# A change to a kernel

A Trainium2 kernel in raw Bass. Each change is traced through the code before it is run; then its result is given, and at the end why.

## The inputs

From the reference program:

~~~python
D_MODEL = 1024
BATCH = 1
SEQ = 512
DEPTH = 2
DEC_BATCH = 8
DEC_SEQ = 1
PAST_LEN = 1024
PAGE_SIZE = 128
ROPE_THETA = 10000.0
LN_EPS = 1e-5
NEG_INF = -1e30
ALPHA = (2 * DEPTH) ** 0.25
BETA = (8 * DEPTH) ** -0.25
N_EVEN = (DEPTH + 1) // 2
N_ODD = DEPTH // 2
WINDOW = 128
SWA_HEADS = 8
SWA_KV_HEADS = 2
SWA_HEAD_DIM = 64
SWA_GROUP = SWA_HEADS // SWA_KV_HEADS
RET_HEADS = 8
RET_DK = 64
RET_DV = 64
RET_CHUNK = 128
SWA_Q_W = SWA_HEADS * SWA_HEAD_DIM
SWA_KV_W = SWA_KV_HEADS * SWA_HEAD_DIM
RET_QK_W = RET_HEADS * RET_DK
RET_V_W = RET_HEADS * RET_DV
EVEN_SPLITS = (SWA_Q_W, SWA_KV_W, SWA_KV_W, RET_QK_W, RET_QK_W, RET_V_W, RET_V_W)
EVEN_IN_W = SWA_Q_W + 2 * SWA_KV_W + 2 * RET_QK_W + 2 * RET_V_W
EVEN_OUT_W = SWA_Q_W + RET_V_W
MLA_HEADS = 8
MLA_Q_RANK = 256
MLA_KV_RANK = 128
MLA_NOPE = 64
MLA_ROPE = 32
MLA_V = 64
MLA_IN_W = MLA_Q_RANK + MLA_KV_RANK + MLA_ROPE
MLA_ROW_W = MLA_KV_RANK + MLA_ROPE
Q_BLOCK = 128
N_MEM = 256
MEM_HEADS = 4
MOE_TOP_K = 2
~~~

The reference program's inputs, by name, type and shape:

~~~text
x_prompt: float32 [1, 512, 1024]
x_sample: float32 [8, 1, 1024]
mem_prompt: float32 [1, 256, 1024]
cache_swa_k: float32 [1, 8, 128, 2, 64]
cache_swa_v: float32 [1, 8, 128, 2, 64]
state_ret: float32 [1, 8, 8, 64, 64]
cache_mla: float32 [1, 80, 128, 160]
page_table: int32 [8, 8]
cache_mem_k: float32 [2, 8, 256, 4, 64]
cache_mem_v: float32 [2, 8, 256, 4, 64]
w_in_even: float32 [1, 1024, 2816]
swa_sink: float32 [1, 8]
ret_gn_g: float32 [1, 512]
ret_gn_b: float32 [1, 512]
w_out_even: float32 [1, 1024, 1024]
w_in_odd: float32 [1, 1024, 416]
mla_q_norm: float32 [1, 256]
mla_kv_norm: float32 [1, 128]
w_uq: float32 [1, 256, 768]
w_uk: float32 [1, 128, 8, 64]
w_uv: float32 [1, 128, 8, 64]
w_out_odd: float32 [1, 512, 1024]
w_mem_q: float32 [2, 1024, 256]
w_mem_k: float32 [2, 1024, 256]
w_mem_v: float32 [2, 1024, 256]
w_mem_o: float32 [2, 256, 1024]
moe_w_group: float32 [2, 1024, 4]
moe_b_group: float32 [2, 4]
moe_w_router: float32 [2, 1024, 16]
moe_b_router: float32 [2, 16]
moe_w_in: float32 [2, 16, 1024, 512]
moe_w_out: float32 [2, 16, 256, 1024]
ln_g: float32 [2, 3, 1024]
ln_b: float32 [2, 3, 1024]
~~~

## The kernel

This version passes the check below. Parts that the changes do not touch are left out, as marked.

~~~python
from contextlib import ExitStack
import numpy as np
import concourse.bass as bass
from concourse import mybir
F32 = mybir.dt.float32
I32 = mybir.dt.int32
U32 = mybir.dt.uint32
ALU = mybir.AluOpType
ACT = mybir.ActivationFunctionType
AX = mybir.AxisListType
P = 128
D = 1024
# ... lines 13 to 17 left out
NT = 5
# ... lines 19 to 108 left out
    before = np.arange(NE)[None, :] < np.arange(NE)[:, None]
# ... lines 110 to 121 left out
def sliding_steps(n):
    out = [("S", 0), ("S", 1), ("W", 0)]
    for i in range(n):
        out += [("T", i)] + ([("S", i + 2)] if i + 2 < n else []) + [("W", i + 1), ("O", i)]
# ... lines 126 to 129 left out
SWA_SAMPLE_ACT = [("kwT",), ("vr", 1), ("swS",), ("g", 0), ("swT",), ("g", 1), ("vgs",), ("raw",), ("swO",)]
RET_WEAVE = {("K", 0): [("memF", 0, 0), ("memF", 0, 1)], ("K", 1): [("mkv", 0, 0)], ("K", 2): [("mkv", 0, 1)], ("K", 3): [("mkT", 0)]}
def alone(i, t):
    return t == 2 and i % 3 == 1
def shared_before(i, t):
    return sum(not alone(n, t) for n in range(i))
def keys(text):
    return [tuple(int(w) if w.isdigit() else w for w in word.split(".")) for word in text.split()]
MEM_PE = [keys("""y.0 skT y.1 sU.0 sU.1 y.2 sU.2 sU.3 retG.3 x.0 x.1 sO x.2 sOt y.3 retG.4 mq.0 mq.1 S.0 x.3 mq.2 S.1 T.0 S.2
                  mq.3 O.0 T.1 S.3 T.2 y.4 kc.0 O.1 T.3 kc.1 O.2 x.4 mo.0 mq.4 mo.1 mqs mo.2 kc.2 ms kc.3 O.3 ms2 mo.3 mT xm.0 mO
                  xm.1 mOs xm.2 mo.4 lg.0 xm.3 lg.1 lg.2 xm.4 rt.0 rt.1 rt.2 lg.3 rt.4 rt.3"""),
          keys("""y.1 x.0 y.2 x.1 y.3 x.2 y.4 mq.0 mq.1 x.3 S.0 S.1 mq.2 mq.3 T.0 S.2 O.0 T.1 mo.0 T.2 x.4 O.1 O.2 mq.4 S.3
                  mo.1 mqs mo.2 kc.0 kc.1 T.3 kc.2 ms kc.3 O.3 ms2 mo.3 mT xm.0 mO xm.1 mOs xm.2 mo.4 lg.0 xm.3 lg.1 lg.2 xm.4 rt.0 rt.1
                  rt.2 lg.3 rt.4 rt.3""")]
MEM_DVE = [keys("""st.0 n.0 st.1 su.0 su.1 n.1 su.2 st.2 su.3 xa.0 n.2 xa.1 so ga.1 xa.2 qz g.4 ga.2 ga.0 st.3 n.3 mx.0 ga.3 sc.0
                   xa.3 mx.1 mx.2 sc.1 sc.2 mx.3 sc.3 st.4 n.4 xa.4 sm.0 sm.1 ga.4 sm.2 nm.0 nm.2 rm nm.1 rsc sm.3 xm.0 nm.3 xm.1
                   sm.4 hb nm.4 xm.3 xm.4"""),
           keys("""qz st.0 n.0 st.1 xa.0 n.1 ga.0 st.2 xa.1 n.2 ga.1 st.3 st.4 n.3 xa.2 n.4 ga.2 xa.3 mx.0 mx.1 ga.3 sc.0 sc.1
                   mx.2 sc.2 sm.0 xa.4 ga.4 nm.0 mx.3 sm.1 sc.3 sm.2 nm.1 nm.2 rm rsc sm.3 xm.0 nm.3 xm.1 sm.4 hb nm.4 xm.3 xm.4""")]
MEM_ACT = [keys("""kst qs tg.3 xa.0 xa.1 xa.2 tg.4 qm.0 qm.1 ex.0 qm.2 xa.3 tc.0 ex.1 ex.2 qm.3 oc.0 tc.1 ex.3 tc.2 kc.0 oc.1 tc.3
                   kc.1 oc.2 xa.4 qr qm.4 qw kc.2 kc.3 oc.3 rex mT mO xm.0 mOs xm.1 xm.2 lc.0 lc.1 lc.2 xm.3 xm.4 lc.3"""),
           keys("""xa.0 xa.1 qm.0 xa.2 qm.1 xa.3 ex.0 ex.1 qm.2 qm.3 tc.0 oc.0 ex.2 tc.1 tc.2 xa.4 oc.1 oc.2 qr ex.3 qm.4 qw kc.0
                   kc.1 tc.3 kc.2 kc.3 oc.3 rex mT mO xm.0 mOs xm.1 xm.2 lc.0 lc.1 lc.2 xm.3 xm.4 lc.3""")]
MEM_POOL = keys("""vm.0 vm.1 vm.2 vm.3 st.0 st.1 st.2 g.4 st.3 st.4 sm.0 sm.1 sm.2 sm.3 sm.4""")
def memory_job(l, name, *rest):
    norm_of = {"y": ("y", 3 * l), "x": ("xT", 3 * l), "mo": ("y", 3 * l + 1), "xm": ("xT", 3 * l + 1), "kc": ("kcT", l), "ms": ("msS", l),
               "S": ("memS", l), "T": ("memT", l), "O": ("memO", l), "mT": ("msT", l), "mO": ("msO", l)}
    if name in ("skT", "retG", "sU", "sO", "sOt"):
        return (name, *rest)
    if name == "rt":
        return (name, l)
    return (*norm_of.get(name, (name, l)), *rest)
# ... lines 162 to 167 stand in the diff
def first_block(e):
    return CAP * e // P
def last_block(e):
    return (CAP * e + CAP - 1) // P
def block_order():
    out = [("X", 0), ("H", 0), ("X", 1)]
    for b in range(BLOCKS_M):
        out += [("H", b + 1)] if b + 1 < BLOCKS_M else []
        out += [("T", b)]
        out += [("X", b + 2)] if b + 2 < BLOCKS_M else []
        out += [("Y", b)]
    return out
LATENT_ACT = keys("""xT.0 sq.1 sq.2 mkV xT.1 sq.3 oin.0 xT.2 oin.1 xT.3 sq.4 oinT.0 oin.2 xT.4 oinT.1 oin.3 oinT.2 oin.4 ukT oinT.3 oinT.4
                       """)
LATENT_PE = [("xT", 2, 0), ("oin", 0), ("xT", 2, 1), ("oi2", 0), ("xT", 2, 2), ("oin", 1), ("xT", 2, 3), ("oinT", 0), ("oin", 2), ("xT", 2, 4), ("oinT", 1),
             ("oin", 3), ("oinT", 2), ("oin", 4), ("ukT",), ("qn", 0), ("oinT", 3), ("kn", 0), ("oinT", 4), ("qn", 1)]
LATENT_JOBS = [key for key in LATENT_PE if key[0] != "oi2" and key not in (("qn", 0), ("oinT", 3), ("kn", 0), ("oinT", 4), ("qn", 1))]
LATENT_JOBS += [("oinT", 3), ("qn", 0), ("oinT", 4), ("kn", 0), ("qn", 1)]
LATENT_BLOCKS_PE = keys("""qrope.0 kn.1 qrT.0 qn.2 qrope.1 S.0 qn.3 S.1 vt.0 qrT.1 S.2 T.0 qrope.2 S.3 T.1 O.0 vt.1 S.4 T.2 O.1 S.5 T.3 O.2
                        qrope.3 qrT.2 S.6 T.4 O.3 S.7 T.5 O.4 qrope.4 qrT.3 S.8 T.6 O.5 ql qrT.4 S.9 T.7 O.6 S.10 T.8 O.7 S.11 T.9 O.8
                        S.12 T.10 O.9 S.13 T.11 O.10 S.14 T.12 O.11 S.15 T.13 O.12 T.14 O.13 T.15 O.14 O.15""")
LATENT_BLOCKS_ACT = keys("""qn.1 kn.1 qrT.0 exp.0 qn.3 exp.1 vt.0 qrT.1 pT.0 exp.2 pT.1 out.0 exp.3 vt.1 pT.2 exp.4 out.1 pT.3 exp.5 out.2
                         qrT.2 pT.4 exp.6 out.3 pT.5 exp.7 out.4 qrT.3 pT.6 exp.8 out.5 ql qrS pT.7 exp.9 out.6 pT.8 exp.10 out.7
                         pT.9 exp.11 out.8 pT.10 exp.12 out.9 pT.11 exp.13 out.10 pT.12 exp.14 out.11 pT.13 exp.15 out.12 pT.14 out.13
                         pT.15 out.14 out.15""")
LATENT_BLOCKS_DVE = keys("""kn.0 qn.0 rot.0 qn.2 rot.1 max.0 max.1 sc.0 sc.1 max.2 rot.2 max.3 sc.2 max.4 sc.3 max.5 sc.4 rot.3 max.6 sc.5
                         max.7 sc.6 rot.4 max.8 sc.7 max.9 sc.8 max.10 sc.9 max.11 sc.10 max.12 sc.11 max.13 sc.12 ga.0.0 max.14 sc.13 ga.0.1
                         max.15 sc.14 ga.1.0 sc.15 ga.1.1""")
LATENT_GROUPS = [slice(0, P), slice(P, 2 * P), slice(2 * P, 3 * P), slice(3 * P, 416)]
LATENT_ROWS = {2: [0], 3: [1], 4: [2, 3, 4]}
LAST_TILES = [4, 0, 1, 2, 3]
LAST_ADDS = [(4, 0), (0, 0), (1, 0), (4, 1), (0, 1), (2, 0), (1, 1), (3, 0), (2, 1), (3, 1)]
# ... lines 200 to 202 left out
def psum_jobs():
# ... lines 204 to 207 left out
    for step, i in sliding_steps(len(SWA_BLOCKS)):
        jobs += SWA_WEAVE[i] if step == "W" else [("swa" + step, i)]
    jobs += SWA_SAMPLE
    for n in range(4):
        jobs += [("retS", n), ("retK", n)] + RET_WEAVE.get(("K", n), [])
        jobs += [("retO", n), ("retU", n)] + RET_WEAVE.get(("U", n), [])
        if n:
            jobs += [("retG", n - 1)]
    for l in range(DEPTH):
        if l == 1:
            jobs += [("mkv", 1, 0), ("mkv", 1, 1)] + LATENT_JOBS
            jobs += [("mla" + key[0], key[1]) if key[0] in ("S", "T", "O") else key for key in LATENT_BLOCKS_PE]
# ... lines 220 to 230 left out
def decoder_step(nc, io, outs):
# ... lines 232 to 236 left out
    W = []
    def last_of(key):
        return max(((*key, t) for t in range(NT)), key=lambda k: J[k])
    def piece(name, src, shape, last):
        W.append((name, src, shape, last))
# ... lines 242 to 279 left out
    WI = {w[0]: n for n, w in enumerate(W)}
# ... lines 281 to 283 left out
    for n, (name, src, shape, last) in enumerate(W):
# ... lines 285 to 287 left out
        def free_from(q):
            released = order_of(W[held[q][-1]][3]) if q in held else -1
# ... lines 290 to 293 left out
        before = held.setdefault(slot, [])
# ... lines 295 to 298 left out
    with ExitStack() as ctx:
# ... lines 300 to 303 left out
        PS = ctx.enter_context(nc.psum_tensor("PS", [P, 4, 1024], F32))
# ... lines 305 to 369 left out
        S = part(4, 64)
# ... lines 371 to 499 left out
        def pair(key):
            return PS[:, J[key] % 4, :]
# ... lines 502 to 514 left out
        def wview(name):
            n = WI[name]
            shape, slot = W[n][2], PLACE[n][0]
# ... lines 518 to 549 left out
        ATT = [("swa", i, b) for i, b in enumerate(SWA_BLOCKS)]
# ... lines 551 to 556 left out
        BLOCKS = {"swa": SWA_BLOCKS, "mem0": MEM_BLOCKS, "mem1": MEM_BLOCKS, "mla": MLA_BLOCKS}
        def att_key(kind, step, i):
            return ("mem" + step, int(kind[3]), i) if kind.startswith("mem") else (kind + step, i)
        SCALE = {"swa": 0.125, "mem0": 0.125, "mem1": 0.125, "mla": 96.0 ** -0.5}
        block = ctx.enter_context(nc.Block())
        @block.sync
        def _(sp):
# ... lines 564 to 569 left out
            def released(n):
                last = W[n][3]
# ... lines 572 to 575 left out
            def load_piece(n):
                name, src, shape, last = W[n]
# ... lines 578 to 641 left out
            for n in range(len(W)):
                if W[n][0][0] == "mk":
                    full(sp, ("memT", 0, 3) if W[n][0][1] else ("swS",))
                    load(mem_tok[:, :, :], io["mem_prompt"][0].rearrange("(m p) d -> p m d", p=P), "mem_loaded")
                if W[n][0] == ("uk",):
# ... lines 647 to 653 left out
                if W[n][0][0] == "mo":
                    memory_cache(W[n][0][1])
                load_piece(n)
                if W[n][0] == ("uq",):
                    expert_rows(0)
            spilled_weights(1, len(W))
# ... lines 660 to 836 left out
                        pool.wait_ge(s["oin_ready"], t + 1)
                        dst = mla_p[0, 0, t * P:t * P + P] if t < 4 else mla_s[0].rearrange("b s r -> (b s) r")
                        pool.dma_start(dst, rows[0:ROWS[t], t, :]).then_inc(s["rows_out"], 16)
                    full(pool, ("oin", 4))
                    for b in range(SP_REQUESTS, DB):
                        request_pages(pool, b, "late_pages_in")
                    pool.wait_ge(s["x_ready"], NT * 2)
                    load_ln(3)
                    for key in MEM_DVE[1]:
                        if key[0] in ("st", "sm"):
                            steps[key[0]](*key[1:])
                dispatch(l)
                if l == 0:
                    for t in range(NT):
                        power(rms[0:ROWS[t], t % 2, 2:4])
                        if t == 0:
                            memory_out(1)
                    pool.wait_ge(s["stored"], 16 * n_stored[0])
                    pool.nop().then_inc(s["moe_done"], 1)
            pool.wait_ge(s["stored"], 16 * n_stored[0])
        @block.tensor
        def _(pe):
            def open_(key):
                n = J[key]
                if n >= 4:
                    pe.wait_ge(pair_free[n % 4], n // 4)
                return PS[:, n % 4, :]
            def close(mm, key):
                mm.then_inc(pair_full[J[key] % 4], 1)
            def unread_products(o, n, right=ident):
                for _ in range(n):
                    pe.matmul(o, ident[:, :], right[:, 0:o.shape[1]], start=True, stop=True)
            def transpose_x(i, t):
# ... lines 870 to 877 stand in the diff
                    mm = pe.transpose(o[:, chunk_cols(k, r)], by_k[:, k, :], ident[0:r, 0:r])
                close(mm, key)
            def group(q):
                return slice(GROUP * q, GROUP * q + GROUP)
            def quarter(q):
                return {"tile_position": (0, 96)} if q == 3 else {}
            def by_feature(key, lhs, rhs, nk, out_rows=slice(0, P), start=True, last=True):
                o = pair(key)
                for k in range(nk):
                    for h in range(2):
                        mm = pe.matmul(o[out_rows, 512 * h:512 * h + HALF], lhs(k), rhs(k)[:, HALF * h:HALF * h + HALF],
                                       start=(k == 0), stop=(k == nk - 1))
                return mm
            def attention_steps(kind, score, apply):
                blocks = BLOCKS[kind]
                base = A0[kind]
                def step_s(i):
                    key = att_key(kind, "S", i)
                    o = open_(key)
                    close(score(i, o, blocks[i]), key)
                def step_t(i):
                    key = att_key(kind, "T", i)
                    o = open_(key)
                    g, w = blocks[i][2:]
                    pe.wait_ge(s["probs_ready"], base + i + 1)
                    b = pbuf[:, (base + i) % 2, :].rearrange("p (g w) -> p g w", g=g)
                    for c in range(w // P):
                        for h in range(g):
                            col = (c * g + h) * P
                            mm = pe.transpose(o[:, col:col + P], b[:, h, c * P:c * P + P], ident[:, :])
                    close(mm, key)
                def step_o(i):
                    key = att_key(kind, "O", i)
                    o = open_(key)
                    taken(pe, att_key(kind, "T", i))
                    g, w = blocks[i][2:]
                    v = pT[:, (base + i) % 2, :].rearrange("p (c g q) -> p c g q", g=g, q=P)
# ... lines 915 to 921 stand in the diff
            for t in range(NT):
                transpose_x(-1, t)
            def memory_features(l, m):
                key = ("memF", l, m)
                o = open_(key)
                pe.wait_ge(s["mem_loaded"], 16 * (l + 1))
                by_k = mem_tok[:, m, :].rearrange("p (f k) -> p k f", k=KD)
                for k in range(KD):
                    mm = pe.transpose(o[:, k * P:k * P + P], by_k[:, k, :], ident[:, :])
                close(mm, key)
            def memory_keys_values(l, m, of=(0, 1)):
                key = ("mkv", l, m)
                o = pair(key)
                if 0 in of:
                    open_(key)
                    taken(pe, ("memF", l, 1))
                for c in of:
                    w = "kv"[c]
                    landed(pe, ("m" + w, l))
                    for k in range(KD):
                        mm = pe.matmul(o[:, 512 * c:512 * c + 256], memF[l][:, k, m * P:m * P + P],
                                       wview(("m" + w, l))[:, k, :], start=(k == 0), stop=(k == KD - 1))
                if 1 in of:
                    close(mm, key)
            def keys_back(l, o):
                for c in range(2):
                    for m in range(2):
                        mm = pe.transpose(o[:, c * 256 + m * P:c * 256 + m * P + P], mk[l][:, m, c * P:c * P + P], ident[:, :])
                return mm
            def memory_keys_back(l):
                key = ("mkT", l)
                o = open_(key)
# ... lines 954 to 987 left out
                    for k in range(KD):
                        for q in range(4):
                            mm = pe.matmul(o[32 * q:32 * q + 8, 0:256], xT[:, k, tile_cols(4)], wview(("ein", 7 + q))[:, k, :],
                                           start=(k == 0), stop=(k == KD - 1), **quarter(q))
                    close(mm, key)
                else:
                    name = ("ein", 7 + 2 * ("vr", "g").index(key[0]) + key[1])
                    tokens(key, name, range(4), slice(0, 256))
            key = ("kaTok",)
            o = open_(key)
            pe.wait_ge(s["rope_done"], 5)
            pe.wait_ge(s["keys_copied"], 1)
            for kv in range(2):
                pe.transpose(o[:, 64 * kv:64 * kv + 64], kaD[0:64, kv, 384:512], ident[0:64, 0:64])
                mm = pe.transpose(o[0:8, 128 + 64 * kv:192 + 64 * kv], kaD[0:64, kv, 512:520], ident[0:64, 0:64])
            close(mm, key)
            taken(pe, ("va",))
            def swa_score(i, o, blk):
                n, h0, g, w = blk
                k0 = max(n - 1, 0) * P
                o = o.rearrange("p (g w) -> p g w", g=g)
                for h in (0, 2, 1, 3):
                    b, c = 64 * (h % 2), (h0 + h) // 2
                    mm = pe.matmul(o[:, bank_pos(h), 0:w], qaT[b:b + 64, c, n * P:n * P + P],
                                   kaD[b:b + 64, h0 // 4, k0:k0 + w], start=True, stop=True)
                return mm
            def swa_apply(i, o, blk, v):
                n, h0, g, w = blk
                t0 = max(n - 1, 0)
                for b in range(2):
                    for c in range(w // P):
                        mm = pe.matmul(o[64 * b:64 * b + 64, 0:256], v_tok[:, t0 + c, 16 * h0:16 * h0 + 64],
# ... lines 1020 to 1025 stand in the diff
            attention("swa", swa_score, swa_apply, sliding_steps(len(SWA_BLOCKS)), between)
            pe.wait_ge(s["cache_in"], 16 * 2 * DB)
            pe.wait_ge(s["newk_in"], 16 * 16)
            def window_keys():
                key = ("kwT",)
                o = open_(key)
                for b in range(DB):
                    mm = pe.transpose(o[:, b * P:b * P + P], Kw[:, b, :], ident[:, :])
                close(mm, key)
            def window_scores():
                key = ("swS",)
                o = open_(key)
                taken(pe, ("kwT",))
                for b in range(DB):
                    q, i = b % 4, b // 4
                    mm = pe.matmul(o[32 * q:32 * q + 32, i * P:i * P + P], qw[:, b, :], pbuf[:, 0, b * P:b * P + P], start=True, stop=True,
                                   **quarter(q))
                close(mm, key)
            n_rows = [0]
            def window_probs_back():
                key = ("swT",)
                o = open_(key)
                n_rows[0] += 1
                pe.wait_ge(s["row_probs"], n_rows[0])
                for i in range(2):
                    mm = pe.transpose(o[:, i * P:i * P + P], sRw[:, i, :], ident[:, :])
                close(mm, key)
            def window_outputs():
                key = ("swO",)
                o = open_(key)
                taken(pe, ("swT",))
                for kv in range(2):
                    for b in range(DB):
# ... lines 1059 to 1065 left out
                if key[0] in steps:
                    steps[key[0]]()
                else:
                    project(key)
            pe.wait_ge(s["rope_done"], 13)
            taken(pe, ("vr", 1))
            def ret_gated(n):
                key = ("retG", n)
                o = open_(key)
                r = ROWS[n]
                if n == 2:
                    unread_products(o[:, 896:1024], 8)
                pe.wait_ge(s["gated_ready"], n + 1)
                for j in range(4):
                    mm = pe.transpose(o[:, j * r:j * r + r], o_t[0:r, n % 2, j * P:j * P + P], ident[0:r, 0:r])
                close(mm, key)
                if n == 3:
                    unread_products(o[:, 896:1024], 8)
            for n in range(4):
                cols = tile_cols(n)
                key = ("retS", n)
                o = open_(key)
                for h in (0, 2, 4, 6, 1, 3, 5, 7):
                    b, c = 64 * (h % 2), h // 2
                    k = 512 * (h % 2) + c * P
                    mm = pe.matmul(o[:, k:k + P], krT[b:b + 64, c, cols], qrT[b:b + 64, c, cols], start=True, stop=True)
                close(mm, key)
                key = ("retK", n)
                o = open_(key)
                for c in range(4):
                    mm = pe.transpose(o[:, c * P:c * P + P], krT[:, c, cols], ident[:, :])
                close(mm, key)
                for step in RET_WEAVE.get(("K", n), []):
# ... lines 1099 to 1104 stand in the diff
                    mm = pe.matmul(o[:, k:k + 64], retP[:, 4 * (h % 2) + h // 2, :], v_tok[:, n, 128 + 64 * h:192 + 64 * h],
                                   start=(h < 2), stop=(n == 0 and h > 5), skip_group_check=True)
                if n:
                    taken(pe, ("retU", n - 1))
                    pe.wait_ge(s["qd_ready"], n)
                    for h in range(8):
                        b, c = 64 * (h % 2), h // 2
                        k = 512 * (h % 2) + 64 * c
                        mm = pe.matmul(o[:, k:k + 64], qd[b:b + 64, c, :], S[b:b + 64, c, :],
                                       start=False, stop=(h > 5), skip_group_check=True)
                close(mm, key)
                key = ("retU", n)
                o = open_(key)
                taken(pe, ("retK", n))
                for c in range(4):
                    mm = pe.matmul(o[:, c * P:c * P + P], kd[:, c * P:c * P + P], v_tok[:, n, 128 + c * P:256 + c * P],
                                   start=True, stop=True)
                close(mm, key)
                for step in RET_WEAVE.get(("U", n), []):
                    memory_steps[step[0]](*step[1:])
                if n:
                    ret_gated(n - 1)
            def sample_keys():
                key = ("skT",)
                o = open_(key)
                for c in range(4):
                    mm = pe.matmul(o[32 * c:32 * c + 8, 0:P], krT[:, c, 512:520], ident[:, :], start=True, stop=True, **quarter(c))
                close(mm, key)
            def state_updates(j):
                if j % 2 == 0:
                    return
                pairs = [(i, open_(("sU", i))) for i in (j - 1, j)]
                taken(pe, ("skT",))
                pe.wait_ge(s["vm_ready"], j + 1)
                for h in range(2):
                    last = []
                    for i, o in pairs:
                        rows_ = slice(32 * i, 32 * i + 8)
                        last.append(pe.matmul(o[:, 512 * h:512 * h + 512], ks_tok[rows_, 0:P], vmk[rows_, 4 * h:4 * h + 4, :], start=True, stop=True,
                                              **({"tile_position": (96, 0)} if i == 3 else {})))
                for (i, o), mm in zip(pairs, last):
                    close(mm, ("sU", i))
# ... lines 1147 to 1152 stand in the diff
                    for q in range(4):
                        mm = pe.matmul(o[32 * q:32 * q + 32, 512 * i:512 * i + 256], q_state[:, 4 * i + q, :], Ss[:, 4 * i + q, :, :],
                                       start=True, stop=True, **quarter(q))
                close(mm, key)
# ... lines 1157 to 1162 stand in the diff
                        at_ = SAMPLE_OF + 8 * (2 * i + par)
                        mm = pe.matmul(o[0:8, 256 * par:256 * par + 256], small[:, at_:at_ + 8], o_state[:, i, :, :], start=(i == 0), stop=(i == 1))
                close(mm, key)
            def out_part(i, k, t):
                if i % 3 == 1:
                    return qmT[:, k, tile_cols(t)]
                if i or k >= 4:
                    return oT[:, k, tile_cols(t)]
                return o_swa[k // 2][:, k % 2, tile_cols(t)] if t < 4 else o_swa_s[:, k, :]
            def out_proj(i, t, pieces, last):
                taken(pe, last)
                key = ("y", i, t)
                o = open_(key)
                if t == NT - 1:
                    for n, name in enumerate(pieces):
                        landed(pe, name)
                        w = wview(name)
                        for k in range(2):
                            for q in range(4):
                                mm = pe.matmul(o[32 * q:32 * q + 8, 0:256], out_part(i, 2 * n + k, t), w[:, k, 256 * q:256 * q + 256],
                                               start=(n == 0 and k == 0), stop=(n == len(pieces) - 1 and k == 1), **quarter(q))
                    close(mm, key)
                    return
                for h in range(2):
                    for n, name in enumerate(pieces):
                        landed(pe, name)
                        w = wview(name)
                        for k in range(2):
                            mm = pe.matmul(o[0:ROWS[t], 512 * h:512 * h + 512], out_part(i, 2 * n + k, t),
                                           w[:, k, 512 * h:512 * h + 512], start=(n == 0 and k == 0),
                                           stop=(n == len(pieces) - 1 and k == 1))
                close(mm, key)
            retention_tail = {"skT": sample_keys, "retG": ret_gated, "sU": state_updates, "sO": state_output, "sOt": state_output_back}
            def memory_stage(l):
# ... lines 1197 to 1224 left out
                def score(i, o, blk):
# ... lines 1226 to 1233 left out
                def apply(i, o, blk, v):
# ... lines 1235 to 1267 left out
                    key = ("msT", l)
                    o = open_(key)
                    n_rows[0] += 1
                    pe.wait_ge(s["row_probs"], n_rows[0])
                    for bank in range(2):
                        for c in range(2):
                            col = (2 * bank + c) * P
                            mm = pe.transpose(o[:, col:col + P], sRm[:, bank, c * P:c * P + P], ident[:, :])
                    close(mm, key)
                def sample_outputs():
                    key = ("msO", l)
                    o = open_(key)
                    taken(pe, ("msT", l))
                    pe.wait_ge(s["vc_in"], 16 * DB * (l + 1))
                    for i in range(2):
                        for c in range(2):
                            for q in range(4):
                                mm = pe.matmul(o[32 * q:32 * q + 32, 256 * i:256 * i + 256], pTm[:, i, c, 32 * q:32 * q + 32], Vc[:, 4 * i + q, c, :],
                                               start=(c == 0), stop=(c == 1), **quarter(q))
                    mm.then_inc(s["outputs_full"], 1)
                def outputs_by_head():
                    key = ("msO", l)
                    pe.wait_ge(s["output_rows"], l + 1)
                    for i in range(2):
                        for h in range(4):
                            c0 = 512 + 8 * (h // 2) + 4 * i
                            mm = pe.matmul(pair(key)[64 * (h % 2):64 * (h % 2) + 64, c0:c0 + 4], sRm[:, i, 64 * h:64 * h + 64], ident[:, h:h + 97:32],
                                           start=True, stop=True)
                    close(mm, key)
                def memory_out(t):
                    out_proj(3 * l + 1, t, [("mo", l)], ("memO", l, t) if t < 4 else ("msO", l))
                def logits(t):
                    key = ("lg", l, t)
# ... lines 1301 to 1306 stand in the diff
                        mm = pe.matmul(o[32 * q:32 * q + 32, 0:ROWS[t]], wr[:, l, k, :], xT[:, k, tile_cols(t)],
                                       start=(k < 4), stop=(k >= 4), **quarter(q))
                    close(mm, key)
                def logits_back(t):
                    key = ("rt", l)
                    o = open_(key) if t == 0 else pair(key)
                    if t == NT - 1:
                        taken(pe, ("xT", 3 * l + 1, t))
# ... lines 1315 to 1320 stand in the diff
                        close(mm, key)
                steps = {**retention_tail, "y": project, "x": lambda t: transpose_x(3 * l, t), "mq": queries, "mqs": sample_queries,
                         **attention_steps(f"mem{l}", score, apply), "kc": cache_keys, "ms": lambda: sample_scores(0),
                         "ms2": lambda: sample_scores(1), "mT": probs_back, "mO": sample_outputs, "mOs": outputs_by_head, "mo": memory_out,
                         "xm": lambda t: transpose_x(3 * l + 1, t), "lg": logits, "rt": logits_back}
                for key in MEM_PE[l]:
                    steps[key[0]](*key[1:])
            def experts(l):
                key = ("rank", l)
                o = open_(key)
                routes = route.rearrange("p a n -> p (a n)")
                pe.wait_ge(s["route_in"], 16)
                pe.matmul(o[:, 0:NT * NE], route[:, 1, :], small[:, FIRST_SLOT:FIRST_SLOT + NT * NE], start=True, stop=False)
                unread_products(o[:, 768:1024], 2, routes)
                pe.wait_ge(s["picks_ready"], l + 1)
                new = picked[:, 4:, :].rearrange("p t e -> p (t e)")
                pe.matmul(o[:, 0:NT * NE], route[:, 0, :], new, start=False, stop=False)
                pe.wait_ge(s["so_far_ready"], l + 1)
                pe.matmul(o[:, 0:NT * NE], route[:, 1, :], so_far.rearrange("p t e -> p (t e)"), start=False, stop=True).then_inc(s["rank_ready"], 1)
# ... lines 1340 to 1346 stand in the diff
                        if v == 0 and n % NT == 0:
                            pe.wait_ge(s["places_ready"], 2 * l + n // NT + 1)
                        mm = pe.matmul(o[32 * q:32 * q + 32, 512 * v:512 * v + P], hot_block[:, v, n, :], hot_place[:, n, :],
                                       start=(n < 4), stop=(n >= 2 * NT - 4), **quarter(q))
                    mm.then_inc(s[signal], 1)
                def block_table(v):
# ... lines 1353 to 1362 stand in the diff
                    by_k = src.rearrange("p (f k) -> p k f", k=KD)
                    for k in range(KD):
                        mm = pe.transpose(o[:, k * P:k * P + P], by_k[:, k, :], ident[:, :])
                        if halfway and k == KD // 2 - 1:
                            mm.then_inc(halfway, 1)
                    return mm
                def hidden(o, w, xT_, halfway=None, second_half=None):
                    for k in range(KD):
                        if second_half and k == KD // 2:
                            step_x(1)
                            taken(pe, second_half)
                        for q in range(4):
                            mm = pe.matmul(o[group(q), 0:512], xT_[:, k, group(q)], w(q, k), start=(k == 0), stop=(k == KD - 1),
                                           **quarter(q))
                        if halfway and k == KD // 2 - 1:
                            mm.then_inc(halfway, 1)
                    return mm
                def units_to_features(o, a):
                    for c in range(2):
                        mm = pe.transpose(o[:, c * P:c * P + P], a[:, c * P:c * P + P], ident[:, :])
                    return mm
                def output(o, w, a, halfway=None):
                    for h in range(2):
                        if h and halfway:
                            mm.then_inc(halfway, 1)
                        for c in range(2):
                            for q in range(4):
                                mm = pe.matmul(o[group(q), 512 * h:512 * h + 512], a[:, c, group(q)], w(q)[:, c, 512 * h:512 * h + 512],
                                               start=(c == 0), stop=(c == 1), **quarter(q))
                    return mm
                def step_x(b):
                    key = ("moeX", l, b)
                    o = open_(key)
                    if b == 0:
                        unread_products(o[:, 768:1024], 3 if l else 4, routes)
# ... lines 1398 to 1502 left out
            def latent_attention():
# ... lines 1504 to 1511 left out
                def oin(t, halves_of_it=range(2)):
                    key = ("oin", t)
                    if halves_of_it[0] == 0:
                        o = open_(key)
                        if t == 0:
                            unread_products(o[:, 896:1024], 6)
# ... lines 1518 to 1602 left out
                def score(i, o, blk):
# ... lines 1604 to 1614 left out
                                       start=False, stop=True, **({"tile_position": (b, 0)} if b == 96 else {}))
                    return mm
                def apply(i, o, blk, v):
# ... lines 1618 to 1624 left out
                steps = {"qn": query_chunk, "qrope": q_rope, "qrT": q_rope_back, "kn": head_keys, "vt": head_values, "ql": sample_latents,
                         **attention_steps("mla", score, apply)}
# ... lines 1627 to 1636 left out
                wide = lambda r0: {"tile_position": (0, 96)} if r0 == 96 else {}
# ... lines 1638 to 1722 left out
        def score_view(kind, i):
            g, w = BLOCKS[kind][i][2:]
            return pair(att_key(kind, "S", i)).rearrange("p (g w) -> p g w", g=g)[:, :, 0:w]
# ... lines 1726 to 1739 left out
        def _(act):
# ... lines 1741 to 1826 left out
            def between(n):
# ... lines 1828 to 1834 left out
            def attention_steps(kind):
                base = A0[kind]
                blocks = BLOCKS[kind]
                def exps(i):
                    n = base + i
                    g = blocks[i][2]
                    act.wait_ge(s["negmax_ready"], n + 1)
                    if kind == "swa":
                        act.activation(sinke[:, n % 2, :], sinke[:, n % 2, :], ACT.Exp)
                    for h in range(g):
                        ins = act.activation(prob_view(kind, i)[:, h, :], score_view(kind, i)[:, h, :], ACT.Exp,
                                             bias=negmax[:, n % 2, h:h + 1], scale=SCALE[kind],
                                             accum_out=rowsum[:, n % 2, h:h + 1])
                    free(ins, att_key(kind, "S", i))
                def probs_turned(i):
                    cols = blocks[i][2] * blocks[i][3]
                    take(att_key(kind, "T", i), pT[:, (base + i) % 2, 0:cols], lambda o: o[:, 0:cols])
                def outputs(i):
                    n, h0, g, w = blocks[i]
                    if kind == "mla":
                        take(att_key(kind, "O", i), oT[:, h0 // 2, tile_cols(n)], lambda o: o[:, 0:P])
                    elif kind == "swa":
                        take(att_key(kind, "O", i), o_swa[h0 // 4][:, :, tile_cols(n)],
                             lambda o: o[:, 0:256].rearrange("p (c q) -> p c q", c=2))
                    else:
                        take(att_key(kind, "O", i), qmT[:, :, tile_cols(n)],
                             lambda o: o[:, 0:256].rearrange("p (c q) -> p c q", c=2))
                return exps, probs_turned, outputs
            def sliding_attention(between):
                exps, probs_turned, outputs = attention_steps("swa")
# ... lines 1865 to 1867 left out
                between(0)
                for i in range(n):
# ... lines 1870 to 1872 left out
                    between(i + 1)
# ... lines 1874 to 1884 left out
            sliding_attention(between)
# ... lines 1886 to 1909 left out
            for n in range(4):
                for at_ in ("K", "U"):
                    for key in RET_WEAVE.get((at_, n), []):
# ... lines 1913 to 1926 left out
            def memory_stage(l):
                exps, probs_turned, outputs = attention_steps(f"mem{l}")
# ... lines 1929 to 2035 left out
            def latent_attention():
# ... lines 2037 to 2092 left out
                exps, probs_turned, outputs = attention_steps("mla")
# ... lines 2094 to 2133 left out
        def _(dve):
# ... lines 2135 to 2171 left out
            def between(n):
# ... lines 2173 to 2177 left out
            def attention_steps(kind):
                base = A0[kind]
                blocks = BLOCKS[kind]
                def maxima(i):
                    n = base + i
                    m = n % 2
                    t, h0, g, w = blocks[i]
                    full(dve, att_key(kind, "S", i))
                    v = score_view(kind, i)
                    if kind == "swa":
                        link(dve.tensor_tensor(v, v, band[:, 256 - w:256].unsqueeze(1).to_broadcast([P, g, w]), ALU.add))
                    if kind == "mla":
                        d = v[:, :, w - P:w]
                        link(dve.tensor_tensor(d, d, band[:, P:256].unsqueeze(1).to_broadcast([P, g, P]), ALU.add))
                    link(dve.tensor_reduce(rowmax[:, m, 0:g], v, AX.X, ALU.max))
                    if kind == "swa":
                        sk = sinkb[:, h0:h0 + g]
                        link(dve.scalar_tensor_tensor(rowmax[:, m, 0:g], rowmax[:, m, 0:g], SCALE[kind], sk, ALU.mult, ALU.max))
                        dve.tensor_scalar(negmax[:, m, 0:g], rowmax[:, m, 0:g], -1.0, None, ALU.mult)
                        dve.tensor_tensor(sinke[:, m, 0:g], sk, rowmax[:, m, 0:g], ALU.subtract).then_inc(s["negmax_ready"], 1)
                    else:
                        dve.tensor_scalar(negmax[:, m, 0:g], rowmax[:, m, 0:g], -SCALE[kind], None, ALU.mult
                                          ).then_inc(s["negmax_ready"], 1)
                def scale(i):
                    m = (base + i) % 2
                    g = blocks[i][2]
                    taken(dve, att_key(kind, "S", i))
                    rsum = rowsum[:, m, 0:g]
                    if kind == "swa":
                        link(dve.tensor_tensor(rsum, rsum, sinke[:, m, 0:g], ALU.add))
                    link(dve.reciprocal(rsum, rsum))
                    for h in range(g):
                        v = prob_view(kind, i)[:, h, :]
                        ins = dve.tensor_scalar(v, v, rowsum[:, m, h:h + 1], None, ALU.mult)
                    ins.then_inc(s["probs_ready"], 1)
                return maxima, scale
            def sliding_attention(between):
                maxima, scale = attention_steps("swa")
# ... lines 2216 to 2220 left out
                between(0)
                for i in range(n):
# ... lines 2223 to 2225 left out
                    between(i + 1)
# ... lines 2227 to 2236 left out
            def window_rows_softmax():
# ... lines 2238 to 2241 left out
                link(dve.scalar_tensor_tensor(st[:, 0:2], st[:, 24:26], SCALE["swa"], sink, ALU.mult, ALU.max))
# ... lines 2243 to 2264 left out
            sliding_attention(between)
# ... lines 2266 to 2415 left out
            def memory_stage(l):
                maxima, scale = attention_steps(f"mem{l}")
# ... lines 2418 to 2613 left out
                    ins.then_inc(sem_["steps"], 1)
                    done[0] += 1
                    dve.wait_ge(sem_["steps"], done[0])
# ... lines 2617 to 2712 left out
            def latent_attention():
# ... lines 2714 to 2739 left out
                maxima, scale = attention_steps("mla")
# ... lines 2741 to 2771 left out
            def project_latents(t):
                if t == 2:
                    dve.wait_ge(s["odd_in"], 32)
                for n in LATENT_ROWS.get(t, []):
# ... lines 2776 to 2821 left out
~~~

## The check

Each version is built for the chip and then run in the instruction-level simulator with its race detector on. The run must end, and the outputs must be finite and agree with the reference within bounds. A version can fail by a data race, a semaphore race, a deadlock, NaN or inf, wrong values, a read of memory that it has not written, or a refusal by the build. The simulator fills memory that was never written with NaN and refuses most reads of bytes that still belong to an earlier tile.

## Change 1, to the kernel above

~~~diff
--- before.py
+++ after.py
@@ -162,6 +162,7 @@
 PAGE_PE = keys("""pcT.0 pcT.1 pcT.2 pcT.3 pcT.4 pS.0 pcT.5 row.0 pcT.6 pcT.7 pS.1 row.1 pT.0 pTn.0 y.0 pT.1 pTn.1 pO.0 pO.1 pOt""")
 PAGE_ACT = keys("""pcT.1 pcT.3 pcT.5 pcT.6 exp.0 exp.1 pT.0 pTn.0 pT.1 pTn.1 pO.0 pO.1""")
 PAGE_DVE = keys("""pcT.0 pcT.2 pcT.4 max.0 pcT.7 scale.0 ga.2.0 ga.2.1 max.1 ga.3.0 scale.1 ga.3.1 ga.4.0 ga.4.1""")
+TURN_UNREAD = {(0, 1): 2, (0, 2): 3, (1, NT - 1): 4, (4, NT - 1): 4, (2, 0): 5}
 SP_REQUESTS = 4
 def block_experts(b):
     return [(4 * b + q) // 3 for q in range(4)]
@@ -870,8 +871,7 @@
                 key = ("xT", i, t)
                 o = open_(key)
                 r = ROWS[t]
-                if i % 3 == 1 and t == NT - 1:
-                    unread_products(o[:, 896:1024], 4)
+                unread_products(o[:, 896:1024], TURN_UNREAD.get((i, t), 0))
                 pe.wait_ge(x_in[t], 16) if i < 0 else wait_normed(pe, i, t)
                 by_k = x[0:r, t, :].rearrange("p (f k) -> p k f", k=KD)
                 for k in range(KD):
@@ -915,7 +915,7 @@
                     close(apply(i, o, blocks[i], v), key)
                 return {"S": step_s, "T": step_t, "O": step_o}
             def attention(kind, score, apply, order, between=None):
-                steps = {**attention_steps(kind, score, apply), "W": between, "samples": between}
+                steps = {**attention_steps(kind, score, apply), "W": between}
                 for st_, i in order:
                     steps[st_](i)
             pe.wait_ge(s["ident_in"], 16)
@@ -1020,6 +1020,8 @@
                                        v[:, c, 2 * b:2 * b + 2, :], start=(c == 0), stop=(c == w // P - 1))
                 return mm
             def between(n):
+                if n == 2:
+                    unread_products(pair(att_key("swa", "O", 0))[:, 896:1024], 4)
                 for key in SWA_WEAVE[n]:
                     project(key)
             project(("qr", 0))
@@ -1099,6 +1101,8 @@
                     memory_steps[step[0]](*step[1:])
                 key = ("retO", n)
                 o = open_(key)
+                if n == 0:
+                    unread_products(o[:, 896:1024], 5)
                 taken(pe, ("retS", n))
                 for h in range(8):
                     k = 512 * (h % 2) + 64 * (h // 2)
@@ -1147,6 +1151,7 @@
             def state_output():
                 key = ("sO",)
                 o = open_(key)
+                unread_products(o[:, 896:1024], 3)
                 taken(pe, ("sU", 3))
                 pe.wait_ge(s["q_state_ready"], 1)
                 for i in range(2):
@@ -1157,6 +1162,7 @@
             def state_output_back():
                 key = ("sOt",)
                 o = open_(key)
+                unread_products(o[:, 896:1024], 2)
                 taken(pe, ("sO",))
                 for par in range(2):
                     for i in range(2):
@@ -1301,6 +1307,8 @@
                     o = open_(key)
                     pe.wait_ge(s["router_in"], 16 * 8)
                     pe.wait_ge(s["wr_zero"], 1)
+                    if t == 1:
+                        unread_products(o[:, 896:1024], 4)
                     taken(pe, ("xT", 3 * l + 1, t))
                     for k in range(KD):
                         q = k % 4
@@ -1315,6 +1323,8 @@
                         for k in range(KD):
                             pe.matmul(o[0:DB, t * 32:t * 32 + 20], xT[:, k, tile_cols(t)], wr[:, l, k, 0:20], start=(k == 0), stop=(k == KD - 1))
                         return
+                    if t == 0:
+                        unread_products(o[:, 896:1024], 2)
                     taken(pe, ("lg", l, t))
                     mm = pe.matmul(o[:, t * 32:t * 32 + 20], logitT[:, tile_cols(t)], small[:, SELECT:SELECT + 20], start=True, stop=True)
                     if t == NT - 2:
@@ -1340,7 +1350,7 @@
                 close(pe.matmul(o[:, 512:512 + NT * NE], route[:, 1, :], new, start=True, stop=True), key)
                 key = ("table", l)
                 o = open_(key)
-                unread_products(o[:, 768:1024], 3, routes)
+                unread_products(o[:, 768:1024], 5, routes)
                 def block_sums(v, signal):
                     for n in range(2 * NT):
                         q = n % 4
@@ -1353,10 +1363,13 @@
                     n = (2 - v) * BLOCKS_M
                     return pe.matmul(o[:, 512 * v + 256:512 * v + 256 + n], table_rows[:, v, :], small[:, SELECT:SELECT + n], start=True, stop=True)
                 block_sums(0, "dest_sums")
+                unread_products(o[:, 768:1024], 1, routes)
                 pe.wait_ge(s["dest_rows"], l + 1)
                 block_table(0).then_inc(s["dest_table"], 1)
+                unread_products(o[:, 768:1024], 1, routes)
                 pe.wait_ge(s["gates_ready"], l + 1)
                 block_sums(1, "gate_sums")
+                unread_products(o[:, 768:1024], 1, routes)
                 pe.wait_ge(s["gate_rows"], l + 1)
                 close(block_table(1), key)
                 def rows_to_features(o, src, halfway=None):
~~~

### Trace

1. The diff, hunk by hunk.
- New table `TURN_UNREAD`; `transpose_x` issues that many filler matmuls into `o[:, 896:1024]` after `open_`.
- The `"samples"` entry leaves the step table of `attention`.
- TensorE `between(2)`: 4 fillers into `pair(att_key("swa", "O", 0))[:, 896:1024]`, with no `open_`.
- `retO` 0: 5 fillers; `sO`: 3; `sOt`: 2; `lg` t=1: 4; `rt` t=0: 2. All go to columns 896:1024, after `open_`.
- `table`: 3 fillers become 5, and three single fillers into 768:1024 stand between the block steps.
- No semaphore count changes.

2. Geometry. `PS` is `[P, 4, 1024]` fp32. Each pair is 4 KiB, two banks: columns 0:512 and 512:1024. Every filler writes the second bank on all 128 partitions with `start=True`. The Trainium skill, PSUM page, states that such a matmul clears the written-bits, not the data, of the whole bank on the quadrants it writes. It also states that two engines in one bank and quadrant at once collide even at different columns. Each filler therefore raises two questions: does it cut an accumulation group, and does another engine touch that bank unordered?

3. Operands. `ident[:, :]` times `right[:, 0:128]` or `routes[:, 0:256]` is fp32 from SBUF into 128 or 256 columns of one bank, which is legal. `pe.wait_ge(s["ident_in"], 16)` precedes all TensorE work, and `pe.wait_ge(s["route_in"], 16)` opens `experts`. A count of 0 runs `range(0)` and emits nothing.

4. `transpose_x`. The old condition `i % 3 == 1 and t == NT - 1` meant (1,4) and (4,4), and both stay at 4. New are (0,1), (0,2) and (2,0). `open_` waits `pair_free[n % 4] >= n // 4`, so the earlier reader of the slot has released it. The transposes come later on the same queue and overwrite their own columns; nothing accumulates. The reader starts only after `close`. These three are safe.

5. `"samples"`. `sliding_steps` yields only S, W, T and O, and the one printed call of `attention` passes it. The removed key is never looked up there.

6. `between(2)`. With n = len(SWA_BLOCKS) above 3, the TensorE order is S0 S1 W0, T0 S2 W1 O0, T1 S3 W2 O1. The filler at W2 writes the pair of `("swaO", 0)` after that job was closed. Its reader is ScalarE: `take(att_key(kind, "O", i), o_swa[...], lambda o: o[:, 0:256]...)`, first bank only. The filler writes the second bank, so this read does not collide with it.

7. Has the slot of O0 passed to another job by then? In `psum_jobs` let J[O0] = j. Then T1 = j+1, S3 = j+2, and the jobs of `SWA_WEAVE[2]` start at j+3. The slot j % 4 returns at j+4, which TensorE opens only after the fillers, since they stand first in `between`. No newer job holds the slot. The previous holder, j−4, was released before `open_(O0)`, whose wait was on `pair_free`. Lines 204 to 207 and `SWA_WEAVE` are left out, but the order above comes from printed lines. Job j+4 writes after the fillers on the same queue, and the PSUM page says matmuls start and complete in program order; its reader waits on that later `close`. `swa_apply` has stopped its groups at O0, all within `0:256`. The unopened write touches a bank with no other user.

8. `retO` at n = 0. The fillers precede the group. The first matmuls carry `start=(h < 2)`: h=0 at column 0 and h=1 at column 512 each clear their bank. Then h=3, 5, 7 write 576, 640 and 704 on cleared bits and overwrite. The highest column is 768, below 896. `taken(pe, ("retS", n))` still follows. The results are unchanged.

9. `sO` and `sOt`. `sO` writes `512 * i:512 * i + 256` with `start=True, stop=True` after the fillers. `sOt` writes columns 0:512 with `start=(i == 0)`, first bank only. Both follow `open_`, and no group is open when the fillers run.

10. `lg` at t = 1 and `rt` at t = 0. `lg` writes `0:ROWS[t]` with `start=(k < 4)` per quadrant, first bank. In `rt`, `o = open_(key) if t == 0`, so the filler has the slot. Its outputs `t * 32:t * 32 + 20` end at column 148. `close` comes at `t == NT - 2`, and in both `MEM_PE` lists rt.3 is last, after rt.0. No reader is active during these fillers.

11. `table`, columns. `block_sums(0)` writes 0:128 and `block_table(0)` writes 256:256+2·BLOCKS_M, both in the first bank. `block_sums(1)` writes 512:640, accumulating over n = 0..9 with `start=(n < 4)` and `stop=(n >= 6)`; quadrant 0 gets n = 0, 4, 8. `block_table(1)` writes from 768 for BLOCKS_M columns. These last two are in the second bank, with the fillers.

12. Fillers after `block_sums(0, "dest_sums")` and after `block_table(0)`. The readers woken by `dest_sums` and `dest_table` have their data in the first bank. The second bank holds nothing yet for this job. The second filler precedes `block_sums(1)`, whose first four matmuls set `start`. Neither cuts a group nor shares a bank with the data being read.

13. Filler after `block_sums(1, "gate_sums")`. The last matmul of the sums carries `mm.then_inc(s[signal], 1)`, so `gate_sums` rises when it completes. The filler comes next with no wait and writes 768:1024 on all four quadrants of the second bank. Does another engine read that bank meanwhile? The following lines are `pe.wait_ge(s["gate_rows"], l + 1)` and `block_table(1)`, which takes `table_rows[:, 1, :]` from SBUF. TensorE has no SBUF write port, so ScalarE or VectorE copies the sums at 512:640 out of PSUM between `gate_sums` and `gate_rows`. The reader's own lines are left out, but the data it needs lies in that bank.

14. Ordering of that read against the filler. The increment of `gate_sums` sits on the matmul before the filler, so the reader's wait does not cover the filler. TensorE's wait on `gate_rows` stands after the filler, so the filler does not wait for the read. In the passing version that wait came directly after the sums and held every later write to the bank until the copy was done. Now a 256-column fp32 matmul starts in the bank at the moment the reader is released into it. The columns are disjoint, so the sums keep their data, and the group is already stopped, so the cleared bits do no harm. By step 2 this is still a collision in one bank and quadrant between a TensorE write and another engine's read, with nothing ordering them.

15. Values after it. `block_table(1)` has `start=True` and overwrites its columns after the filler, so no wrong value comes from accumulation.

16. Weighing. Steps 4 to 12 close: each filler either follows `open_` before any signal, or lands in the bank that the active reader does not use. The write without `open_` in `between(2)` closes by the job count of step 7. The one fault is the filler between `gate_sums` and `gate_rows`, unordered on every schedule, first met in `experts(0)`. The forecast is a data race in the form of a PSUM bank conflict in the second bank of the `("table", 0)` pair; a pass would need the detector to judge by bytes alone.

Verdict before the run: it fails with a data race (chance of passing: 22 in 100).

### Result

The version failed with a data race.

~~~text
PsumBankConflict: PSUM bank conflict (core 0): Activation READ(PS) and the earlier PE WRITE(PS) both use PSUM bank 1, partitions 0-31, and nothing orders them: the earlier instruction is PE instruction #1388 and engine Activation is only synchronized with PE instructions through #1387.
Prior Instruction I-4651 :  PE Matmult out=[dt.float32@PS_set+768:[[4096, 128], [1, 256]]] in=[dt.float32@qdec_set:[[512, 128], [1, 256]], dt.float32@ident_set:[[128, 128], [1, 128]]] start_tensor_calc=True stop_tensor_calc=True tile_size=(128, 128) tile_position=(0, 0) 
Current Instruction I-10038 : ACT Activation wait:S[gate_sums]>=1 out=[dt.float32@arena_set+12014:[[20928, 128], [1, 128]]] in=[dt.float32@PS_set+512:[[4096, 128], [1, 128]], 0, 1, 0] func=ActivationFunctionType.Copy  update:S[gate_rows]++1
~~~

## Trying a fix

Steps 13 and 14 found it: PE #1388 is the filler at 768, the Activation reading 512:640 waits `gate_sums` and covers PE only through #1387. The filler can follow the wait on `gate_rows`, which that Activation raises; the first bank may still be read after `dest_table`.

~~~diff
--- before.py
+++ after.py
@@ -1370,6 +1370,6 @@
                 pe.wait_ge(s["gates_ready"], l + 1)
                 block_sums(1, "gate_sums")
+                pe.wait_ge(s["gate_rows"], l + 1)
                 unread_products(o[:, 768:1024], 1, routes)
-                pe.wait_ge(s["gate_rows"], l + 1)
                 close(block_table(1), key)
                 def rows_to_features(o, src, halfway=None):
~~~

TensorE now waits for the Activation that raises `gate_rows`, so its read of 512:640 is finished before the filler writes that bank. `block_table(1)` still follows with `start=True` and overwrites its columns. No count or space total changes, and no wait is added, so no deadlock is expected. The remaining risk is a second conflict at a filler reached after `experts(0)`; each of those printed either follows `open_` before any signal, or lands in the bank that the active reader does not use, which makes a pass likely. Chance of passing: 92 in 100.

The patched version passed the check.

The run confirms the diagnosis, though the patched version was not run on a chip. The patch cures the fault and keeps the filler, but the filler no longer fills the wait for the copy: it now stands between that wait and `block_table(1)`. The filler could instead join the one before the wait on `gates_ready`. The clause on reads of the first bank after `dest_table` rests on left-out lines. The hunks were not tested alone.

## Why change 1 failed

The rule comes from the Trainium skill, PSUM page: two engines must not access one bank and quadrant at once, even at disjoint columns. Before the change the wait on `gate_rows` directly followed the sums and held back `block_table(1)`, the next write to that bank. By the same page a chip would likely be harmed (not run): an overlap raises `PSUM_COLLISION`, status 1004, and the reader mostly gets wrong data.

The trace in hindsight. Steps 13 and 14 decided it, and they hold. Step 13 inferred the reader, whose lines are left out; the message shows it to be a ScalarE Copy waiting for the first `gate_sums`, which fits `experts(0)`. The doubt of step 16 is settled: for accesses of two different engines to PSUM the detector judges by bank and quadrant, not by bytes. Steps 7 and 12 rested partly on left-out lines (`SWA_WEAVE`, the readers behind `dest_sums` and `dest_table`). The patched version keeps those fillers and passes, so the simulator accepts them; on the chip they are not run. The trace named no second fault, and the run showed none.

To carry over. When a filler matmul into unused PSUM columns is added after a matmul that carries a semaphore increment, find the bank that the woken engine reads. If the filler writes that bank in any quadrant that is read, before TensorE waits for that read, and the reader's wait does not cover the filler, nothing orders the two and they can collide, however disjoint the columns are.
